# A change to a kernel

A Trainium2 kernel in raw Bass for eight cores. Each change is traced through the code before it is run; then its result is given, and at the end why.

## The inputs

From the reference program:

~~~python
D_MODEL = 1024
BATCH = 16
SEQ = 2048
DEPTH = 1
N_META = 16
POOL_WIDTH = 512
POOL_WINDOWS = (2, 4, 8, 16)
POOL_GROUP = POOL_WIDTH // len(POOL_WINDOWS)
HEAD_DIM = 64
N_HEADS = 8
N_KV_HEADS = 2
Q_PER_KV = N_HEADS // N_KV_HEADS
ATTN_WIDTH = N_HEADS * HEAD_DIM
KV_WIDTH = N_KV_HEADS * HEAD_DIM
WINDOW = 128
BLOCK = 128
ROT_DIM = HEAD_DIM // 4
ROPE_THETA = 500000.0
MIX_WIDTH = POOL_WIDTH + ATTN_WIDTH
IN_WIDTH = POOL_WIDTH + ATTN_WIDTH + 2 * KV_WIDTH
N_GROUPS = 4
EXPERTS_PER_GROUP = 4
N_EXPERTS = N_GROUPS * EXPERTS_PER_GROUP
TOP_K = 2
D_EXPERT = 256
EPS = 1e-6
NEG_INF = -1e30
kernel_name = "hymba_pool_swa_sink_hmoe"
def setup_inputs(seed: int = 0) -> dict:
    key = jax.random.key(seed)
    ks = jax.random.split(key, 20)
    f32 = jnp.float32
    n = lambda k, shape, s: jax.random.normal(k, shape, f32) * s
    return {
        "x": n(ks[0], (BATCH, SEQ, D_MODEL), 1.0),
        "meta_tokens": n(ks[1], (N_META, D_MODEL), 1.0),
        "attn_norm_gain": 1.0 + n(ks[2], (DEPTH, D_MODEL), 0.02),
        "w_in": n(ks[3], (DEPTH, D_MODEL, IN_WIDTH), D_MODEL ** -0.5),
        "w_pool": n(ks[4], (DEPTH, len(POOL_WINDOWS), POOL_GROUP, POOL_GROUP), POOL_GROUP ** -0.5),
        "pool_scale": 1.0 + n(ks[5], (DEPTH, POOL_WIDTH), 0.02),
        "q_norm_gain": 1.0 + n(ks[6], (DEPTH, HEAD_DIM), 0.02),
        "k_norm_gain": 1.0 + n(ks[7], (DEPTH, HEAD_DIM), 0.02),
        "attn_sinks": n(ks[8], (DEPTH, N_HEADS), 0.5),
        "w_out": n(ks[9], (DEPTH, MIX_WIDTH, D_MODEL), MIX_WIDTH ** -0.5),
        "ffn_norm_gain": 1.0 + n(ks[10], (DEPTH, D_MODEL), 0.02),
        "w_group_router": n(ks[11], (DEPTH, D_MODEL, N_GROUPS), D_MODEL ** -0.5),
        "w_expert_router": n(ks[12], (DEPTH, D_MODEL, N_EXPERTS), D_MODEL ** -0.5),
        "w_gate": n(ks[13], (DEPTH, N_EXPERTS, D_MODEL, D_EXPERT), D_MODEL ** -0.5),
        "w_up": n(ks[14], (DEPTH, N_EXPERTS, D_MODEL, D_EXPERT), D_MODEL ** -0.5),
        "w_down": n(ks[15], (DEPTH, N_EXPERTS, D_EXPERT, D_MODEL), D_EXPERT ** -0.5),
    }
~~~

## The kernel

This version passes the check below. Parts that the changes do not touch are left out, as marked.

~~~python
import math
import contextlib
import numpy as np
import concourse.bass as bass
import concourse.mybir as mybir
from concourse.bass_utils import run_bass_kernel_spmd
F32 = mybir.dt.float32
BF16 = mybir.dt.bfloat16
I32 = mybir.dt.int32
ALU = mybir.AluOpType
AF = mybir.ActivationFunctionType
AX = mybir.AxisListType
D = 1024
SEQ = 2048
NSEQ = 2
NT = 32
NE = 16
NTT = NSEQ * SEQ // 128
# ... lines 19 to 24 stand in the diff
CLB = (1, 2, 3, 3, 3, 1)
WROW = 8 * 512 + 2 * 1024
POOLW = (2, 4, 8, 16)
# ... lines 28 to 36 left out
        self.name, self.banks, self.base, self.left = name, banks, None, 0
        self.free_at = 0.0
        self.accs = []
class Tracker:
# ... lines 41 to 70 left out
    def sem(self, key):
        if key not in self.sems:
            self.sems[key] = self.stack.enter_context(self.nc.semaphore("s_" + key))
            self.cnt[key] = 0
        return self.sems[key]
    def op(self, eng, fn, r=(), w=(), dma=None, cost=300.0, nb=0.0, ps=()):
        o = Op()
        o.eng, o.fn, o.r, o.w, o.dma = eng, fn, tuple(r), tuple(w), dma
        o.deps, o.sig, o.sigval, o.blk = [], dma is not None, 0, self.blk
        o.cost, o.nb, o.ps, o.end, o.known = cost, nb, tuple(ps), None, None
        for p in o.ps:
            p.left += 1
        if self.cur is not None:
            self.step_ops.setdefault(self.cur, []).append(o)
        else:
            self.ops.append(o)
        return o
# ... lines 88 to 212 left out
    def flush(self, place=False):
# ... lines 214 to 223 left out
        for o in ops:
            if o.sig:
                key = o.dma or o.eng
                self.sem(key)
# ... lines 228 to 250 left out
        with self.nc.Block() as blk:
            for eng in engs:
                def body(e, eng=eng):
                    dmakeys = []
                    for o in ops:
                        if o.eng != eng:
                            continue
                        for key, val in todo[id(o)]:
                            e.wait_ge(self.sems[key], val)
                        ins = o.fn(e)
                        if o.sig:
                            ins.then_inc(self.sems[o.dma or o.eng], 16 if o.dma else 1)
# ... lines 263 to 265 left out
                    for key in dmakeys:
                        if know.get(key, 0) < self.cnt[key]:
                            e.wait_ge(self.sems[key], self.cnt[key])
# ... lines 269 to 271 left out
def build_nc():
    nc = bass.Bass("TRN2", target_bir_lowering=False)
    dr = {}
    def din(name, shape):
        dr[name] = nc.dram_tensor(name, list(shape), F32, kind="ExternalInput").ap()
# ... lines 277 to 280 left out
    din("w_pool", (4, 128, 128))
    din("pscale", (1, 512))
    din("qg", (1, 64))
    din("kg", (1, 64))
    din("sinks", (1, 8))
    din("w_out", (D, D))
# ... lines 287 to 298 stand in the diff
        def sb(name, shape, dt=F32):
            return st.enter_context(nc.sbuf_tensor(name, list(shape), dt))
        ident = sb("ident", [128, 128], BF16)
# ... lines 302 to 308 stand in the diff
                def sb1(name, shape, dt=F32):
                    return s1.enter_context(nc.sbuf_tensor("p1_" + name, list(shape), dt))
                psum = s1.enter_context(nc.psum_tensor("p1_ps", [128, 4096], F32))
                def P(fn, r=(), w=(), cost=300.0, **kw):
                    return T.op("pool", fn, r=r, w=w, cost=cost, **kw)
                def V(fn, r=(), w=(), cost=300.0, **kw):
                    return T.op("dve", fn, r=r, w=w, cost=cost, **kw)
                def A(fn, r=(), w=(), cost=300.0, **kw):
                    return T.op("act", fn, r=r, w=w, cost=cost, **kw)
                def E(fn, r=(), w=(), cost=300.0, **kw):
                    return T.op("pe", fn, r=r, w=w, cost=cost, **kw)
                def load(dst, src, key, w, r=(), kb=64, nb=0.0, **kw):
                    T.op("sp", lambda e: e.dma_start(out=dst, in_=src, **kw), r=r, w=w, dma=key,
                         cost=2000.0 + kb * 5.0, nb=nb)
# ... lines 323 to 339 left out
                SG = sb1("SG", [128, 17, 10, 16])
                um = sb1("um", [128, 512], BF16)
                vm = sb1("vm", [128, 128], BF16)
# ... lines 343 to 358 stand in the diff
                xt = [sb1("xt%d" % i, [128, 1024]) for i in range(5)]
                junk = [sb1("junk%d" % i, [128, 1024], BF16) for i in range(2)]
                xb = [sb1("xb%d" % i, [128, 1024], BF16) for i in range(2)]
# ... lines 362 to 372 left out
                PTm = [sb1("PTm%d" % i, [128, 512], BF16) for i in range(2)]
                rD = [sb1("rD%d" % i, [128, 2, 4]) for i in range(2)]
# ... lines 375 to 386 stand in the diff
                    p = PT("%s%d" % (name, nps[0]), banks)
                    return p, "ps_" + p.name
                def f32of(p, lo, hi):
# ... lines 390 to 399 stand in the diff
                        load(dst(stg[s_]), src, "L_stg%d_%d" % (s_, j), ks, kb=kb)
                    cast(stg[s_], ["stg%d_%d" % (s_, j) for j in range(2)])
                def xload(lt, nb=0.0):
                    s5 = (lt + 1) % 5
                    load(xt[s5][:], dr["x"][lt * 128:(lt + 1) * 128, :], "D_xt%d" % s5, ["xt%d" % s5], kb=512, nb=nb)
                P(lambda e: e.memset(xt[0][:], 0.0), w=["xt0"], cost=960.0)
# ... lines 406 to 488 left out
                for g, w_ in enumerate(POOLW):
# ... lines 490 to 508 left out
                    P(lambda e, ph=ph, w_=w_: e.affine_select(out=ph, in_=ph, pattern=[[-1, 16]], compare_op=ALU.is_ge,
                                                              fill=0.0, base=w_ - 17, channel_multiplier=1), r=[k3], w=[k3])
                    V(lambda e, g=g, ph=ph: e.tensor_copy(out=Pm[0:16, g, :], in_=ph[0:16, :]), r=[k3, "Pm"], w=["Pm"])
                H1SET = ["identf", "pf0", "pf1"] + ["pg%d" % g for g in range(4)] + ["ph%d" % g for g in range(4)]
# ... lines 513 to 534 stand in the diff
                wop = mb
                wplb = xb[1][:, 0:512]
                wplT = xb[1][:, 512:1024]
                def fold_weights():
                    def cast(t, ks):
                        V(lambda e: e.tensor_copy(out=wplb, in_=t[:, 0:512]), r=ks, w=["xb1"], cost=500.0)
                    stage([(lambda t: t[:, 0:512].rearrange("p (g d) -> p g d", g=4), dr["w_pool"].rearrange("g c d -> c g d"))],
                          cast, 256)
                    p, kp = pt("wt", 1)
                    def tr(e):
                        for g in range(4):
                            ins = e.transpose(out=bf16of(p, g * 128, (g + 1) * 128), in_=wplb[:, g * 128:(g + 1) * 128], identity=ident[:])
# ... lines 547 to 552 left out
                    for g in range(4):
                        def cast(t, ks, g=g):
                            A(lambda e: e.activation(out=wop[g % 2][:], in_=t[:, 0:1024], func=AF.Copy), r=ks, w=["mb%d" % (g % 2)],
                              cost=1050.0)
                        stage([(lambda t: t[:, 0:1024], dr["w_out"][g * 128:(g + 1) * 128, :])], cast, 512)
                        q, kq = pt("wf", 2)
                        def mm(e, g=g, q=q):
                            for nh in range(2):
# ... lines 561 to 567 stand in the diff
                        def cast(t, ks, hl=hl):
                            A(lambda e: e.activation(out=woa[:, hl, :], in_=t[:, 0:1024], func=AF.Copy), r=ks, w=["woa%d" % hl],
                              cost=1050.0)
                        stage([(lambda t: t[0:64, 0:1024], dr["w_out"][512 + hl * 64:512 + (hl + 1) * 64, :]),
                               (lambda t: t[64:128, 0:1024], dr["w_out"][512 + (4 + hl) * 64:512 + (5 + hl) * 64, :])], cast, 256)
                    load(fgb[:], dr["fg"].partition_broadcast(128), "L_fgb", ["fgb"], kb=512)
# ... lines 574 to 611 left out
                        def f(e):
                            for k in range(8):
                                ins = e.matmul(dst(), lhsT=xT[s2][:, k, :], rhs=win[:, k, lo:hi], start=(k == 0), stop=(k == 7))
                            return ins
# ... lines 616 to 662 left out
                def stageB(a, gt, first):
# ... lines 664 to 679 left out
                        def f(e):
                            for g in range(2):
                                pr = slice(g * 64, (g + 1) * 64)
                                ins = e.matmul(f32of(q, g * 512, (g + 1) * 512), lhsT=keys[pr, 512:640], rhs=qc[pr, 0:512],
                                               start=True, stop=True)
                            return ins
# ... lines 686 to 729 left out
                    def ty(e):
                        for b in range(4):
                            ins = e.transpose(out=bf16of(t, b * 128, (b + 1) * 128), in_=yt[s2][:, b * 128:(b + 1) * 128],
                                              identity=ident[:])
                        return ins
# ... lines 735 to 741 stand in the diff
                        def f(e):
                            for nh in range(2):
                                cs = slice(nh * 512, (nh + 1) * 512)
                                for j in range(4):
                                    js = slice(j * 128, (j + 1) * 128)
                                    ins = e.matmul(f32of(p, nh * 512, nh * 512 + 512), lhsT=(yT if att else mixT)[s2][:, js],
                                                   rhs=(woa if att else wpf)[:, j, cs], start=(not att and j == 0),
# ... lines 749 to 772 stand in the diff
                    kmt = "mTt%d" % s2
                    V(lambda e: e.tensor_copy(out=mTt[s2][:].rearrange("p k t -> p (k t)"), in_=bf16of(q, 0, 1024)), r=[kq], w=[kmt],
                      ps=[q], cost=700.0)
                    u, ku = pt("rt", 1)
                    def rt_(e):
                        for k in range(8):
                            ins = e.matmul(f32of(u, 0, 20), lhsT=mTt[s2][:, k, :], rhs=wr[:, k, :], start=(k == 0), stop=(k == 7))
# ... lines 780 to 783 left out
                def route(g0, n):
# ... lines 785 to 819 left out
                    t1, tab3, p6, ga, gb = c(77, 78), c(78, 81), c(82, 88), c(88, 90), c(90, 92)
                    TT(w1, den, gprob, ALU.mult)
                    TT(w2, w1, aa, ALU.mult)
                    TT(s4, oh1, oh2, ALU.add)
                    RV(lambda e: e.tensor_scalar(out=nn, in0=s4[:, :, 0:3:2], scalar1=-1.0, scalar2=1.0, op0=ALU.mult, op1=ALU.add))
                    TT(p6[:, :, 0:3], s4[:, :, 0:1].to_broadcast([128, n, 3]), s4[:, :, 1:4], ALU.mult)
                    TT(p6[:, :, 3:4], s4[:, :, 1:2], s4[:, :, 3:4], ALU.mult)
# ... lines 827 to 857 stand in the diff
                    TT(tab3[:, :, 0:1], t1, oh1[:, :, 0:1], ALU.add)
                    TT(tab3[:, :, 2:3], t1, oh1[:, :, 0:1], ALU.add)
                    RV(lambda e: e.tensor_scalar(out=tab3[:, :, 1:2], in0=tab3[:, :, 0:1], scalar1=-1.0, scalar2=1.0, op0=ALU.mult,
# ... lines 861 to 900 stand in the diff
                    stageB(lt + 1, lt, first=(lt % TPS == 0))
# ... lines 902 to 909 stand in the diff
                def sb1(name, shape, dt=F32):
                    return s1.enter_context(nc.sbuf_tensor("e_" + name, list(shape), dt))
                psum = s1.enter_context(nc.psum_tensor("e_ps", [128, 4096], F32))
                def P(fn, r=(), w=(), cost=300.0, **kw):
                    return T.op("pool", fn, r=r, w=w, cost=cost, **kw)
                def V(fn, r=(), w=(), cost=180.0, **kw):
                    return T.op("dve", fn, r=r, w=w, cost=cost, **kw)
                def A(fn, r=(), w=(), cost=300.0, **kw):
                    return T.op("act", fn, r=r, w=w, cost=cost, **kw)
                def E(fn, r=(), w=(), cost=300.0, **kw):
                    return T.op("pe", fn, r=r, w=w, cost=cost, **kw)
                NM, NY = 5, 3
                regs = {}
                def limit(e, v):
                    if v not in regs:
                        regs[v] = e.to_reg(v)
                    return dict(bounds_check=regs[v], oob_is_err=False)
                wbuf = [[sb1("w%s%d" % (n, i), [128, WROW], BF16) for i in range(NLANE)] for n in "ab"]
                mhb = [sb1("mhb%d" % i, [128, MROW]) for i in range(NM)]
                mTt = [sb1("mTt%d" % i, [128, 8, 128], BF16) for i in range(3)]
                sg = [sb1("sg%d" % i, [128, 2, 256]) for i in range(3)]
                hid = [sb1("hid%d" % i, [128, 2, 256], BF16) for i in range(3)]
                hidT = [sb1("hidT%d" % i, [128, 4, 128], BF16) for i in range(3)]
# ... lines 933 to 940 stand in the diff
                utmp = sb1("utmp", [128, NJ, NCL])
                dAB = [sb1("d" + n, [128, NCL]) for n in "AB"]
# ... lines 943 to 953 stand in the diff
                    p = PT("%s%d" % (name, nps[0]), banks)
                    return p, "eps_" + p.name
                def f32of(p, lo, hi):
# ... lines 957 to 963 stand in the diff
                cnt, nuf, bse, pm = sc[:, 0, :], sc[:, 1, :], sc[:, 4, :], sc[:, 5, :]
                cum = [sc[:, 2, :], sc[:, 3, :]]
                k = "sc"
                def SV(fn, **kw):
                    V(fn, r=[k], w=[k], **kw)
# ... lines 969 to 974 left out
                src = 0
                for sh in (1, 2, 4, 8, 16):
                    a_, b_ = cum[src], cum[1 - src]
                    SV(lambda e, a_=a_, b_=b_, sh=sh: e.tensor_copy(out=b_[:, 0:sh], in_=a_[:, 0:sh]))
                    SV(lambda e, a_=a_, b_=b_, sh=sh: e.tensor_tensor(out=b_[:, sh:NCL], in0=a_[:, sh:NCL], in1=a_[:, 0:NCL - sh],
# ... lines 980 to 1009 stand in the diff
                    kx = "x%d" % x
                    seq = [4 * (c // 6) + cl[c % 6] for c in range(NCL)]
                    seq.append(seq[-1])
                    for c in range(NCL):
                        P(lambda e, c=c, d=d, v=float(seq[c + 1] - seq[c]): e.memset(d[:, c:c + 1], v), w=["d%d_%d" % (x, c)], cost=60.0)
# ... lines 1015 to 1019 left out
                    P(lambda e, sm=sm: e.memset(sm[:], 0.0), w=[kx + "s"], cost=100.0)
                    for l in range(NLANE):
                        lo, hi = l * SEGL, min((l + 1) * SEGL, NJ)
                        V(lambda e, sm=sm, ex_=ex_, lo=lo, hi=hi: e.tensor_tensor(
                            out=sm[:, lo + 1:hi], in0=ex_[:, lo + 1:hi], in1=ex_[:, lo:hi - 1], op=ALU.is_equal),
# ... lines 1025 to 1031 stand in the diff
                        out=ex_[:, 0:NJ], in0=sm[:, 0:NJ], scalar=65536.0, in1=ex_[:, 0:NJ], op0=ALU.mult, op1=ALU.add),
# ... lines 1033 to 1039 stand in the diff
                    wt = [wbuf[x][l] for x in range(2)]
                    first = t % SEGL == 0
                    for x in range(2):
                        T.op("pool", lambda e, x=x: e.indirect_dma_start(
                            out=wt[x][:, :], out_offset=None, in_=wscr,
                            in_offset=bass.IndirectOffsetOnAxis(ap=widx[x][:, t:t + 1], axis=0), **({} if first else limit(e, NE * 128 - 1))),
                            r=["widx%d" % x], w=[kw[x]], dma="G_w%d_%d" % (x, l), cost=8000.0)
                    km = "mhb%d" % sm
                    T.op("pool", lambda e: e.indirect_dma_start(
                        out=mhb[sm][:, :], out_offset=None, in_=mh,
                        in_offset=bass.IndirectOffsetOnAxis(ap=toki[:, t:t + 1], axis=0),
# ... lines 1051 to 1113 left out
def kernel(x, meta_tokens, attn_norm_gain, w_in, w_pool, pool_scale, q_norm_gain, k_norm_gain,
# ... lines 1115 to 1122 left out
    for b in range(4):
        for gsel in range(2):
            h = gsel * 4 + b
# ... lines 1126 to 1131 stand in the diff
        "w_in": w_in_p,
        "w_pool": f(w_pool)[0],
        "pscale": f(pool_scale).reshape(1, 512),
        "qg": f(q_norm_gain).reshape(1, 64),
        "kg": f(k_norm_gain).reshape(1, 64),
        "sinks": f(attn_sinks).reshape(1, 8),
        "w_out": f(w_out)[0],
# ... lines 1139 to 1147 stand in the diff
    nc = _NC_CACHE["nc"]
    in_maps = []
    for c in range(ncores):
        m = dict(shared)
        m["x"] = np.ascontiguousarray(x[c * per:(c + 1) * per].reshape(per * SEQ, D))
# ... lines 1153 to 1155 left out
    return np.concatenate(outs, axis=0)
~~~

## The check

Each version is built for the chip and then run in the instruction-level simulator with its race detector on. The run must end, and the outputs must be finite and agree with the reference within bounds. A version can fail by a data race, a semaphore race, a deadlock, NaN or inf, wrong values, a read of memory that it has not written, or a refusal by the build. The simulator fills memory that was never written with NaN and refuses most reads of bytes that still belong to an earlier tile.

## Change 1, to the kernel above

~~~diff
--- before.py
+++ after.py
@@ -19,6 +19,7 @@
 NCL = 24
 NJ = (NSEQ * SEQ + NCL * 127) // 128
 NLANE = 4
+NMH = 6
 SEGL = -(-NJ // NLANE)
 MROW = 1552
 CLA = (0, 0, 0, 1, 2, 2)
@@ -287,12 +288,9 @@
     din("fg", (1, D))
     din("wgr", (D, 4))
     din("wer", (D, 16))
-    din("w_gate", (NE, D, 256))
-    din("w_up", (NE, D, 256))
-    din("w_down", (NE, 256, D))
+    din("w_exp", (NE * 128, WROW))
     out = nc.dram_tensor("out", [NSEQ * SEQ, D], F32, kind="ExternalOutput").ap()
     mh = nc.dram_tensor("mh", [NSEQ * SEQ, MROW], F32, kind="Internal").ap()
-    tab = nc.dram_tensor("tab", [NCL * NTT * 128, 2], BF16, kind="Internal").ap()
     wscr = nc.dram_tensor("wscr", [NE * 128, WROW], BF16, kind="Internal").ap()
     with contextlib.ExitStack() as st:
         T = Tracker(nc, st)
@@ -302,7 +300,11 @@
         tri = sb("tri", [128, 128], BF16)
         ones128 = sb("ones128", [128, 128], BF16)
         Acum = sb("Acum", [128, NTT + 1, NCL], BF16)
-        sent = sb("sent", [128, 256], BF16)
+        A24 = sb("A24", [128, NTT, NCL], BF16)
+        OR = sb("OR", [128, NTT, 128], BF16)
+        rkq = sb("rkq", [128, NTT])
+        tokc = sb("tokc", [128, NTT], BF16)
+        pio = sb("pio", [128, 1])
         def phase1():
             TPS = SEQ // 128
             with contextlib.ExitStack() as s1:
@@ -343,16 +345,14 @@
                 KTm = sb1("KTm", [128, 128], BF16)
                 Vm = sb1("Vm", [128, 2, 65], BF16)
                 LG = sb1("LG", [128, NTT, 20])
-                RB = sb1("RB", [128, 8, 96])
-                A24 = sb1("A24", [128, 8, NCL], BF16)
-                rkt = sb1("rkt", [128, 8, NCL])
-                cbase = sb1("cbase", [128, NCL])
-                slf = sb1("slf", [128, NTT])
-                sli = sb1("sli", [128, NTT], I32)
-                GT = sb1("GT", [128, NTT, 16])
-                tokc = sb1("tokc", [128, NTT, 2], BF16)
-                toki = sb1("toki", [128, NTT, 2], I32)
-                cbi = sb1("cbi", [128, NCL], I32)
+                RB = sb1("RB", [128, 4, 96])
+                rkt = sb1("rkt", [128, 4, NCL])
+                rkv = sb1("rkv", [128, 3, 4])
+                rki = sb1("rki", [128, 4], I32)
+                iori = sb1("iori", [128, 128], I32)
+                iorf = sb1("iorf", [128, 128], BF16)
+                pioi = sb1("pioi", [128, 1], I32)
+                tokci = sb1("tokci", [128, NTT], I32)
                 uring = [sb1("ur%d" % i, [128, 512], BF16) for i in range(3)]
                 vring = [sb1("vr%d" % i, [128, 2, 65], BF16) for i in range(3)]
                 qkring = [sb1("qkr%d" % i, [128, 640], BF16) for i in range(3)]
@@ -375,12 +375,11 @@
                 yt = [sb1("yt%d" % i, [128, 512], BF16) for i in range(2)]
                 yT = [sb1("yT%d" % i, [128, 512], BF16) for i in range(2)]
                 mixT = [sb1("mixT%d" % i, [128, 512], BF16) for i in range(2)]
-                mhs = [sb1("mhs%d" % i, [128, 1536]) for i in range(2)]
+                mhs = [sb1("mhs%d" % i, [128, MROW]) for i in range(NMH)]
                 h1t = [t[:, 512:1536] for t in mhs]
                 mb = [t[:, 0:512].bitcast(BF16) for t in mhs]
                 mTt = [sb1("mTt%d" % i, [128, 8, 128], BF16) for i in range(2)]
-                cstg = [sb1("cstg%d" % i, [128, 1024]) for i in range(3)]
-                wtile = [sb1("wtile%d" % i, [128, WROW], BF16) for i in range(2)]
+                stg = [mhs[3 + i][:, 0:1280] for i in range(3)]
                 nps = [0]
                 def pt(name, banks):
                     nps[0] += 1
@@ -390,10 +389,9 @@
                     return psum[:, p.base * 512 + lo:p.base * 512 + hi]
                 def bf16of(p, lo, hi):
                     return psum[:, p.base * 512:(p.base + 1) * 512].bitcast(BF16)[:, lo:hi]
-                stg = [wtile[i // 2][:, (i % 2) * 2560:(i % 2 + 1) * 2560].bitcast(F32) for i in range(4)]
                 sgi = [0]
                 def stage(parts, cast, kb):
-                    s_ = sgi[0] % 4
+                    s_ = sgi[0] % 3
                     sgi[0] += 1
                     for j, (dst, src) in enumerate(parts):
                         ks = ["stg%d_%d" % (s_, i) for i in ((j,) if len(parts) == 2 else (0, 1))]
@@ -513,22 +511,14 @@
                 H1SET2 = ["ang", "tA", "tB", "angi", "sinT", "cosT", "nsinT", "mq", "mk"]
                 P(lambda e: e.memset(ones128[:], 1.0), w=["ones128"])
                 P(lambda e: e.memset(Acum[:, 0, :], 0.0), w=["Acum"])
-                P(lambda e: e.memset(GT[:], 0.0), w=["GT"])
-                identv = sb1("identv", [128, 128], I32)
-                P(lambda e: e.iota(identv[:], pattern=[[1, 128]], base=0, channel_multiplier=0), w=["identv"])
-                P(lambda e: e.memset(sent[:], 0.0), w=["sent"])
-                P(lambda e: e.memset(sent[:].rearrange("p (r c) -> p r c", c=2)[:, :, 0:1], float(NTT)), r=["sent"], w=["sent"])
-                P(lambda e: e.iota(toki[:, :, 0], pattern=[[1, NTT]], base=0, channel_multiplier=0), w=["toki_a"])
-                P(lambda e: e.iota(toki[:, :, 1], pattern=[[0, NTT]], base=0, channel_multiplier=1), w=["toki_b"])
-                V(lambda e: e.tensor_copy(out=tokc[:], in_=toki[:]), r=["toki_a", "toki_b"], w=["tokc"])
-                V(lambda e: e.tensor_copy(out=sent[:].rearrange("p (r c) -> p r c", c=2)[:, :, 1], in_=identv[:]), r=["identv", "sent"], w=["sent"])
-                P(lambda e: e.iota(cbi[:], pattern=[[NTT * 128, NCL]], base=0, channel_multiplier=0), w=["cbi"])
-                V(lambda e: e.tensor_copy(out=cbase[:], in_=cbi[:]), r=["cbi"], w=["cbase"])
-                tabv = tab.rearrange("(k p r) c -> k p (r c)", p=128, r=128)
-                for k6 in range(NCL * NTT // 128):
-                    T.op("sp", lambda e, k6=k6: e.dma_start(out=tabv[k6], in_=sent[:]), r=["sent"], w=["tab%d" % k6],
-                         dma="Z_%d" % k6, cost=3000.0)
-                TABF = ["tab%d" % k6 for k6 in range(NCL * NTT // 128)]
+                for i in range(NMH):
+                    P(lambda e, i=i: e.memset(mhs[i][:, 1536:MROW], 0.0), w=["gate%d" % i], cost=100.0)
+                P(lambda e: e.iota(iori[:], pattern=[[1, 128]], base=0, channel_multiplier=0), w=["iori"])
+                P(lambda e: e.iota(pioi[:], pattern=[[0, 1]], base=0, channel_multiplier=1), w=["pioi"])
+                P(lambda e: e.iota(tokci[:], pattern=[[1, NTT]], base=0, channel_multiplier=0), w=["tokci"])
+                V(lambda e: e.tensor_copy(out=iorf[:], in_=iori[:]), r=["iori"], w=["iorf"])
+                V(lambda e: e.tensor_copy(out=pio[:], in_=pioi[:]), r=["pioi"], w=["pio"])
+                V(lambda e: e.tensor_copy(out=tokc[:], in_=tokci[:]), r=["tokci"], w=["tokc"])
                 P(lambda e: e.memset(tri[:], 1.0), w=["tri"])
                 P(lambda e: e.affine_select(out=tri[:], in_=tri[:], pattern=[[1, 128]], compare_op=ALU.is_gt,
                                             fill=0.0, base=0, channel_multiplier=-1), r=["tri"], w=["tri"])
@@ -561,7 +551,7 @@
                                 ins = e.matmul(f32of(q, nh * 512, (nh + 1) * 512), lhsT=wplT[:, g * 128:(g + 1) * 128],
                                                rhs=wop[g % 2][:, nh * 512:(nh + 1) * 512], start=True, stop=True)
                             return ins
-                        E(mm, r=["wplT", "mb%d" % (g % 2)], w=[kq], ps=[q], cost=600.0)
+                        E(mm, r=["wplT", "xb1", "mb%d" % (g % 2)], w=[kq], ps=[q], cost=600.0)
                         A(lambda e, g=g, q=q: e.activation(out=wpf[:, g, :], in_=f32of(q, 0, 1024), func=AF.Copy), r=[kq],
                           w=["wpf"], ps=[q], cost=1100.0)
                     for hl in range(4):
@@ -735,7 +725,7 @@
                     E(ty, r=["yt%d" % s2, "ident"], w=[kt, "ty_%d" % s2, "yT%d" % s2], ps=[t], cost=320.0)
                     V(lambda e: e.tensor_copy(out=yT[s2][:], in_=bf16of(t, 0, 512)), r=[kt], w=["yT%d" % s2], ps=[t], cost=430.0)
                 def stageC(a, gtt):
-                    s2, s3, s5 = a % 2, a % 3, a % 5
+                    s2, s3, s5, s6 = a % 2, a % 3, a % 5, gtt % NMH
                     kx = "xt%d" % s5
                     p, kp = pt("wo", 2)
                     def wo(att):
@@ -749,24 +739,23 @@
                                                    stop=(att and j == 3))
                             return ins
                         return f
-                    E(wo(False), r=["mixT%d" % s2, "wpf", "ty_%d" % s2], w=[kp, "h1t%d" % s2, "mb%d" % s2], ps=[p], cost=1760.0)
+                    E(wo(False), r=["mixT%d" % s2, "wpf", "ty_%d" % s2], w=[kp, "h1t%d" % s6, "mb%d" % s6], ps=[p], cost=1760.0)
                     E(wo(True), r=["yT%d" % s2, kp] + WOA, w=[kp + "b"], ps=[p], cost=1760.0)
-                    ky = "h1t%d" % s2
-                    V(lambda e: e.tensor_tensor(out=h1t[s2][:], in0=f32of(p, 0, 1024), in1=xt[s5][:], op=ALU.add),
-                      r=[kp + "b", kx], w=[ky] + (H1SET if a == 2 else H1SET2 if a == 1 else []), ps=[p], cost=1250.0)
+                    ky = "h1t%d" % s6
+                    V(lambda e: e.tensor_tensor(out=h1t[s6][:], in0=f32of(p, 0, 1024), in1=xt[s5][:], op=ALU.add),
+                      r=[kp + "b", kx], w=[ky] + (H1SET if gtt == 0 else H1SET2 if gtt == 1 else ["stg%d_%d" % (gtt - 3, j) for j in range(2)] if 3 <= gtt < 6 else []), ps=[p], cost=1250.0)
                     r0 = gtt * 128
                     ss, rstd = st_[s3][:, 4:5], st_[s3][:, 5:6]
                     kss, krs = "sC%d" % s3, "rsC%d" % s3
-                    A(lambda e: e.activation(out=junk[1][:], in_=h1t[s2][:], func=AF.Square, accum_out=ss), r=[ky], w=[kss, "junk1"], cost=1250.0)
+                    A(lambda e: e.activation(out=junk[1][:], in_=h1t[s6][:], func=AF.Square, accum_out=ss), r=[ky], w=[kss, "junk1"], cost=1250.0)
                     rstd_chain(ss, 1.0 / D, rstd, kss, krs)
-                    kmb = "mb%d" % s2
-                    V(lambda e: e.scalar_tensor_tensor(out=mb[s2][:], in0=h1t[s2][:], scalar=rstd, in1=fgb[:], op0=ALU.mult,
+                    kmb = "mb%d" % s6
+                    V(lambda e: e.scalar_tensor_tensor(out=mb[s6][:], in0=h1t[s6][:], scalar=rstd, in1=fgb[:], op0=ALU.mult,
                                                        op1=ALU.mult), r=[ky, krs, "fgb"], w=[kmb], cost=1290.0)
-                    T.op("sp", lambda e: e.dma_start(out=mh[r0:r0 + 128, 0:1536], in_=mhs[s2][:]), r=[ky, kmb], dma="S_mhs%d" % s2, cost=5500.0)
                     q, kq = pt("tm", 1)
                     def t3(e):
                         for k in range(8):
-                            ins = e.transpose(out=bf16of(q, k * 128, (k + 1) * 128), in_=mb[s2][:, k * 128:(k + 1) * 128],
+                            ins = e.transpose(out=bf16of(q, k * 128, (k + 1) * 128), in_=mb[s6][:, k * 128:(k + 1) * 128],
                                               identity=ident[:])
                         return ins
                     E(t3, r=[kmb, "ident"], w=[kq, "mTt%d" % s2], ps=[q], cost=600.0)
@@ -827,31 +816,33 @@
                     TT(p6[:, :, 4:5], s4[:, :, 2:3], s4[:, :, 3:4], ALU.mult)
                     TT(p6[:, :, 5:6], s4[:, :, 1:2], s4[:, :, 2:3], ALU.mult)
                     gk = "%d" % g0
-                    V(lambda e: e.tensor_tensor(out=A24[:, 0:n, :].rearrange("p t (g k) -> p t g k", g=4),
+                    An = A24[:, g0:g0 + n, :]
+                    V(lambda e: e.tensor_tensor(out=An.rearrange("p t (g k) -> p t g k", g=4),
                                                 in0=goh.unsqueeze(3).to_broadcast([128, n, 4, 6]),
-                                                in1=p6.unsqueeze(2).to_broadcast([128, n, 4, 6]), op=ALU.mult), r=[k], w=["A24"], cost=370.0)
-                    for i in range(n):
-                        V(lambda e, i=i: e.tensor_tensor(out=Acum[:, g0 + i + 1, :], in0=Acum[:, g0 + i, :], in1=A24[:, i, :],
-                                                         op=ALU.add), r=["A24", "Acum"], w=["Acum"], cost=180.0)
+                                                in1=p6.unsqueeze(2).to_broadcast([128, n, 4, 6]), op=ALU.mult), r=[k], w=["A" + gk],
+                      cost=270.0)
+                    for i in range(g0, g0 + n):
+                        V(lambda e, i=i: e.tensor_tensor(out=Acum[:, i + 1, :], in0=Acum[:, i, :], in1=A24[:, i, :], op=ALU.add),
+                          r=["A" + gk, "Acum"], w=["Acum"], cost=180.0)
                     q, kq = pt("rk", 1)
                     def rk(e):
-                        e.matmul(f32of(q, 0, n * NCL), lhsT=tri[:], rhs=A24[:, 0:n, :].rearrange("p t c -> p (t c)"),
-                                 start=True, stop=False)
+                        e.matmul(f32of(q, 0, n * NCL), lhsT=tri[:], rhs=An.rearrange("p t c -> p (t c)"), start=True, stop=False)
                         return e.matmul(f32of(q, 0, n * NCL), lhsT=ones128[:],
                                         rhs=Acum[:, g0:g0 + n, :].rearrange("p t c -> p (t c)"), start=False, stop=True)
-                    E(rk, r=["A24", "Acum", "tri", "ones128"], w=[kq], ps=[q], cost=350.0)
+                    E(rk, r=["A" + gk, "Acum", "tri", "ones128"], w=[kq, "rkt"], ps=[q], cost=250.0)
                     V(lambda e: e.tensor_tensor(out=rkt[:, 0:n, :], in0=f32of(q, 0, n * NCL).rearrange("p (t c) -> p t c", c=NCL),
-                                                in1=cbase[:].unsqueeze(1).to_broadcast([128, n, NCL]), op=ALU.add),
-                      r=[kq, "cbase"], w=["rkt"], ps=[q], cost=350.0)
-                    V(lambda e: e.tensor_tensor(out=rkt[:, 0:n, :], in0=rkt[:, 0:n, :], in1=A24[:, 0:n, :], op=ALU.mult),
-                      r=["rkt", "A24"], w=["rkt"], cost=350.0)
-                    V(lambda e: e.tensor_reduce(out=slf[:, g0:g0 + n], in_=rkt[:, 0:n, :], axis=AX.X, op=ALU.add),
-                      r=["rkt"], w=["slf" + gk], cost=350.0)
-                    V(lambda e: e.tensor_copy(out=sli[:, g0:g0 + n], in_=slf[:, g0:g0 + n]), r=["slf" + gk], w=["sli" + gk], cost=150.0)
-                    for i in range(g0, g0 + n):
-                        T.op("pool", lambda e, i=i: e.indirect_dma_start(
-                            out=tab, out_offset=bass.IndirectOffsetOnAxis(ap=sli[:, i:i + 1], axis=0),
-                            in_=tokc[:, i, :], in_offset=None), r=["sli" + gk, "tokc"] + TABF, dma="X_%d" % (i % 8), cost=3000.0)
+                                                in1=An, op=ALU.mult), r=[kq, "A" + gk], w=["rkt"], ps=[q], cost=300.0)
+                    V(lambda e: e.tensor_reduce(out=rkv[:, 0, 0:n], in_=rkt[:, 0:n, :], axis=AX.X, op=ALU.add),
+                      r=["rkt"], w=["rk0"], cost=250.0)
+                    V(lambda e: e.tensor_scalar(out=rkv[:, 1, 0:n], in0=rkv[:, 0, 0:n], scalar1=-63.5, scalar2=1.0 / 128, op0=ALU.add,
+                                                op1=ALU.mult), r=["rk0"], w=["rk1"], cost=180.0)
+                    V(lambda e: e.tensor_copy(out=rki[:, 0:n], in_=rkv[:, 1, 0:n]), r=["rk1"], w=["rki"], cost=180.0)
+                    V(lambda e: e.tensor_copy(out=rkq[:, g0:g0 + n], in_=rki[:, 0:n]), r=["rki"], w=["rkq" + gk], cost=180.0)
+                    V(lambda e: e.scalar_tensor_tensor(out=rkv[:, 2, 0:n], in0=rkq[:, g0:g0 + n], scalar=-128.0, in1=rkv[:, 0, 0:n],
+                                                       op0=ALU.mult, op1=ALU.add), r=["rkq" + gk, "rk0"], w=["rk2"], cost=180.0)
+                    V(lambda e: e.tensor_tensor(out=OR[:, g0:g0 + n, :], in0=iorf[:].unsqueeze(1).to_broadcast([128, n, 128]),
+                                                in1=rkv[:, 2, 0:n].unsqueeze(2).to_broadcast([128, n, 128]), op=ALU.is_equal),
+                      r=["rk2", "iorf"], w=["OR" + gk], cost=150.0 * n)
                     TT(t1, nn[:, :, 1:2], oh1[:, :, 1:2], ALU.mult)
                     TT(t1, t1, oh1[:, :, 2:3], ALU.add)
                     TT(t1, t1, nn[:, :, 0:1], ALU.mult)
@@ -861,40 +852,24 @@
                                                  op1=ALU.add))
                     TT(ga, tab3[:, :, 0:2], w1.to_broadcast([128, n, 2]), ALU.mult)
                     TT(gb, tab3[:, :, 1:3], w2.to_broadcast([128, n, 2]), ALU.mult)
-                    V(lambda e: e.tensor_tensor(out=GT[:, g0:g0 + n, 0:2], in0=ga, in1=gb, op=ALU.add), r=[k, "GT"], w=["GT" + gk])
-                    T.op("sp", lambda e: e.dma_start(
-                        out=mh[g0 * 128:(g0 + n) * 128, 1536:MROW].rearrange("(t p) c -> p t c", p=128), in_=GT[:, g0:g0 + n, :]),
-                        r=["GT", "GT" + gk], dma="S_GT" + gk, cost=3000.0)
-                PIECES = [("g", 0), ("u", 0), ("g", 1), ("u", 1), ("d", 0), ("d", 1)]
+                    for i in range(n):
+                        s6 = (g0 + i) % NMH
+                        V(lambda e, i=i, s6=s6: e.tensor_tensor(out=mhs[s6][:, 1536:1538], in0=ga[:, i, :], in1=gb[:, i, :], op=ALU.add),
+                          r=[k], w=["gate%d" % s6], cost=130.0)
+                        r0 = (g0 + i) * 128
+                        T.op("sp", lambda e, s6=s6, r0=r0: e.dma_start(out=mh[r0:r0 + 128, :], in_=mhs[s6][:]),
+                             r=["h1t%d" % s6, "mb%d" % s6, "gate%d" % s6], dma="S_mhs%d" % s6, cost=5500.0)
                 def conv(k, nb):
-                    e_, pi = divmod(k, 6)
-                    kind, hh = PIECES[pi]
-                    s_ = k % 3
-                    key = "cstg%d" % s_
-                    wt = wtile[e_ % 2]
-                    kwt = "wtile%d" % (e_ % 2)
-                    if kind in ("g", "u"):
-                        src = dr["w_gate" if kind == "g" else "w_up"][e_, hh * 512:(hh + 1) * 512, :].rearrange("(k p) f -> p k f", p=128)
-                        load(cstg[s_][:].rearrange("p (k f) -> p k f", k=4), src, "D_" + key, [key], kb=512, nb=nb)
-                        off = 0 if kind == "g" else 256
-                        dst = wt[:, 0:4096].rearrange("p (k f) -> p k f", k=8)[:, hh * 4:(hh + 1) * 4, off:off + 256]
-                        sv = cstg[s_][:].rearrange("p (k f) -> p k f", k=4)
-                    else:
-                        load(cstg[s_][:], dr["w_down"][e_, hh * 128:(hh + 1) * 128, :], "D_" + key, [key], kb=512, nb=nb)
-                        dst = wt[:, 4096 + hh * 1024:4096 + (hh + 1) * 1024]
-                        sv = cstg[s_][:]
-                    first = ["stg%d_%d" % (2 * e_ + i, j) for i in range(2) for j in range(2)] if e_ < 2 else []
-                    A(lambda e: e.activation(out=dst, in_=sv, func=AF.Copy), r=[key], w=[kwt + kind + str(hh)] + first, cost=1050.0)
-                    if pi == 5:
-                        T.op("sp", lambda e: e.dma_start(out=wscr[e_ * 128:(e_ + 1) * 128, :], in_=wt[:]),
-                             r=[kwt + k_ + str(h) for k_ in "gud" for h in range(2)], dma="S_" + kwt, cost=8000.0)
-                BATCH = {8: 0, 16: 8, 24: 16, 28: 24, 31: 28, 32: 31}
+                    r0, c0 = (k // 3) * 128, (k % 3) * 2048
+                    T.op("pool", lambda e: e.dma_start(out=wscr[r0:r0 + 128, c0:c0 + 2048], in_=dr["w_exp"][r0:r0 + 128, c0:c0 + 2048]),
+                         w=["wscr%d" % (k % 4)], dma="C_%d" % (k % 4), cost=6000.0, nb=nb)
+                BATCH = {4: 0, 8: 4, 12: 8, 16: 12, 20: 16, 24: 20, 28: 24, 31: 28, 32: 31}
                 T0, TP = 45000.0, 13500.0
                 stageA(0, 0)
                 for lt in range(NTT):
                     t0 = T0 + TP * lt
                     if lt > 0:
-                        xload(lt, nb=t0 - 2.0 * TP)
+                        xload(lt, nb=t0 - 3.2 * TP)
                     stageA(lt + 1, 1 + lt % TPS, gt=lt)
                     if lt == 0:
                         fold_weights()
@@ -902,8 +877,9 @@
                     stageC(lt + 1, lt)
                     if lt + 1 in BATCH:
                         route(BATCH[lt + 1], lt + 1 - BATCH[lt + 1])
-                    for i in range(3):
-                        conv(3 * lt + i, t0 + TP * i / 3.0)
+                    if lt % 2 == 0:
+                        for i in range(3):
+                            conv(3 * lt // 2 + i, t0 + TP * 2 * i / 3.0)
                 T.flush(place=True)
         def experts():
             with contextlib.ExitStack() as s1:
@@ -933,8 +909,6 @@
                 ybuf = [sb1("ybuf%d" % i, [128, 1024]) for i in range(NY)]
                 sc = sb1("sc", [128, 6, NCL])
                 sci = sb1("sci", [128, NCL], I32)
-                pio_i = sb1("pio_i", [128, 1], I32)
-                pio = sb1("pio", [128, 1])
                 uio_i = sb1("uio_i", [128, NJ, NCL], I32)
                 uio = sb1("uio", [128, NJ, NCL])
                 ucmp = sb1("ucmp", [128, NJ, NCL])
@@ -943,11 +917,14 @@
                 ex = [sb1("ex" + n, [128, NJ + 1]) for n in "AB"]
                 same = [sb1("same" + n, [128, NLANE * SEGL]) for n in "AB"]
                 widx = [sb1("widx" + n, [128, NJ], I32) for n in "AB"]
-                rw = sb1("rw", [128, 4])
-                rwi = sb1("rwi", [128, 1], I32)
-                trow = sb1("trow", [128, 256], BF16)
-                tokf = sb1("tokf", [128, 128])
-                toki = sb1("toki", [128, 128], I32)
+                qm = sb1("qm", [128, NTT, NCL])
+                qt = sb1("qt", [128, NTT])
+                OQ = sb1("OQ", [128, NTT, NJ], BF16)
+                OV = sb1("OV", [128, NTT, 2, NJ], BF16)
+                p1 = sb1("p1", [128, 1])
+                p2 = sb1("p2", [128, 1])
+                tokf = sb1("tokf", [128, 2, NJ])
+                toki = sb1("toki", [128, NJ], I32)
                 nps = [0]
                 def pt(name, banks):
                     nps[0] += 1
@@ -957,7 +934,6 @@
                     return psum[:, p.base * 512 + lo:p.base * 512 + hi]
                 def bf16of(p, lo, hi):
                     return psum[:, p.base * 512:(p.base + 1) * 512].bitcast(BF16)[:, lo:hi]
-                P(lambda e: e.iota(pio_i[:], pattern=[[0, 1]], base=0, channel_multiplier=1), w=["pio_i"], cost=200.0)
                 P(lambda e: e.iota(uio_i[:], pattern=[[1, NJ], [0, NCL]], base=0, channel_multiplier=0), w=["uio_i"], cost=1500.0)
                 p, kp = pt("cn", 1)
                 E(lambda e: e.matmul(f32of(p, 0, NCL), lhsT=ones128[:], rhs=Acum[:, NTT, :], start=True, stop=True), w=[kp], ps=[p])
@@ -980,30 +956,41 @@
                                                                       op=ALU.add))
                     src = 1 - src
                 cumu = cum[src]
-                V(lambda e: e.tensor_copy(out=pio[:], in_=pio_i[:]), r=["pio_i"], w=["pio"])
-                V(lambda e: e.tensor_scalar(out=pm, in0=cumu, scalar1=pio[:], scalar2=None, op0=ALU.is_le), r=[k, "pio"], w=[k])
-                SV(lambda e: e.tensor_reduce(out=rw[:, 0:1], in_=pm, axis=AX.X, op=ALU.add))
-                SV(lambda e: e.tensor_tensor(out=bse, in0=pm, in1=nuf, op=ALU.mult))
-                SV(lambda e: e.tensor_reduce(out=rw[:, 1:2], in_=bse, axis=AX.X, op=ALU.add))
-                SV(lambda e: e.tensor_scalar(out=rw[:, 2:3], in0=rw[:, 0:1], scalar1=float(NTT), scalar2=pio[:], op0=ALU.mult, op1=ALU.add))
-                SV(lambda e: e.tensor_tensor(out=rw[:, 3:4], in0=rw[:, 2:3], in1=rw[:, 1:2], op=ALU.subtract))
-                V(lambda e: e.tensor_copy(out=rwi[:], in_=rw[:, 3:4]), r=[k], w=["rwi"])
-                P(lambda e: e.tensor_copy(out=trow[:], in_=sent[:]), w=["trow"], cost=400.0)
-                T.op("pool", lambda e: e.indirect_dma_start(
-                    out=trow[:], out_offset=None, in_=tab.rearrange("(k r) c -> k (r c)", r=128),
-                    in_offset=bass.IndirectOffsetOnAxis(ap=rwi[:], axis=0), **limit(e, NCL * NTT - 1)),
-                    r=["rwi", "trow"], w=["trow"], dma="G_trow", cost=3000.0)
+                SV(lambda e: e.tensor_tensor(out=bse, in0=cumu, in1=nuf, op=ALU.subtract))
+                V(lambda e: e.tensor_tensor(out=qm[:], in0=A24[:], in1=bse.unsqueeze(1).to_broadcast([128, NTT, NCL]), op=ALU.mult),
+                  r=[k], w=["qm"], cost=900.0)
+                V(lambda e: e.tensor_reduce(out=qt[:], in_=qm[:], axis=AX.X, op=ALU.add), r=["qm"], w=["qt"], cost=900.0)
+                V(lambda e: e.tensor_tensor(out=qt[:], in0=qt[:], in1=rkq[:], op=ALU.add), r=["qt"], w=["qt"])
+                V(lambda e: e.tensor_copy(out=uio[:], in_=uio_i[:]), r=["uio_i"], w=["uio"], cost=900.0)
+                V(lambda e: e.tensor_scalar(out=p1[:], in0=pio[:], scalar1=1.0, scalar2=None, op0=ALU.add), w=["p1"])
+                V(lambda e: e.tensor_scalar(out=p2[:], in0=pio[:], scalar1=float(NSEQ * SEQ + 1), scalar2=None, op0=ALU.add), w=["p2"])
                 q, kq = pt("tt", 1)
-                def tt(e):
-                    tv = trow[:].rearrange("p (r c) -> p r c", c=2)
-                    e.transpose(out=bf16of(q, 0, 128), in_=tv[:, :, 0], identity=ident[:])
-                    return e.transpose(out=bf16of(q, 128, 256), in_=tv[:, :, 1], identity=ident[:])
-                E(tt, r=["trow"], w=[kq], ps=[q])
-                V(lambda e: e.tensor_copy(out=tokf[:], in_=bf16of(q, 128, 256)), r=[kq], w=["tokf"], ps=[q])
-                V(lambda e: e.scalar_tensor_tensor(out=tokf[:], in0=bf16of(q, 0, 128), scalar=128.0, in1=tokf[:], op0=ALU.mult,
-                                                   op1=ALU.add), r=[kq, "tokf"], w=["tokf"], ps=[q])
-                V(lambda e: e.tensor_copy(out=toki[:], in_=tokf[:]), r=["tokf"], w=["toki"])
-                V(lambda e: e.tensor_copy(out=uio[:], in_=uio_i[:]), r=["uio_i"], w=["uio"], cost=900.0)
+                for h in range(2):
+                    hs_ = slice(h * NTT // 2, (h + 1) * NTT // 2)
+                    V(lambda e, hs_=hs_: e.tensor_tensor(
+                        out=OQ[:, hs_, :], in0=uio[:, :, 0].unsqueeze(1).to_broadcast([128, NTT // 2, NJ]),
+                        in1=qt[:, hs_].unsqueeze(2).to_broadcast([128, NTT // 2, NJ]), op=ALU.is_equal),
+                      r=["uio", "qt"], w=["OQ%d" % h], cost=1000.0)
+                    V(lambda e, hs_=hs_: e.tensor_scalar(out=OV[:, hs_, 0, :], in0=OQ[:, hs_, :], scalar1=p1[:], scalar2=None, op0=ALU.mult),
+                      r=["OQ%d" % h, "p1"], w=["OVa%d" % h], cost=600.0)
+                    V(lambda e, hs_=hs_: e.tensor_tensor(out=OV[:, hs_, 1, :], in0=OQ[:, hs_, :],
+                                                         in1=tokc[:, hs_].unsqueeze(2).to_broadcast([128, NTT // 2, NJ]), op=ALU.mult),
+                      r=["OQ%d" % h], w=["OVb%d" % h], cost=1000.0)
+                    def tt(e, h=h):
+                        for i in range(h * NTT // 2, (h + 1) * NTT // 2):
+                            ins = e.matmul(f32of(q, 0, 2 * NJ), lhsT=OR[:, i, :], rhs=OV[:, i, :, :].rearrange("p a b -> p (a b)"),
+                                           start=(i == 0), stop=(i == NTT - 1))
+                        return ins
+                    E(tt, r=["OVa%d" % h, "OVb%d" % h], w=[kq], ps=[q], cost=2000.0)
+                V(lambda e: e.tensor_scalar(out=tokf[:, 0, :], in0=f32of(q, 0, NJ), scalar1=0.0, scalar2=p2[:], op0=ALU.is_equal,
+                                            op1=ALU.mult), r=[kq, "p2"], w=["tokf0"], ps=[q])
+                V(lambda e: e.tensor_tensor(out=tokf[:, 0, :], in0=f32of(q, 0, NJ), in1=tokf[:, 0, :], op=ALU.add), r=[kq, "tokf0"],
+                  w=["tokf0"], ps=[q])
+                V(lambda e: e.tensor_scalar(out=tokf[:, 1, :], in0=f32of(q, NJ, 2 * NJ), scalar1=128.0, scalar2=-1.0, op0=ALU.mult,
+                                            op1=ALU.add), r=[kq], w=["tokf1"], ps=[q])
+                V(lambda e: e.tensor_tensor(out=tokf[:, 0, :], in0=tokf[:, 0, :], in1=tokf[:, 1, :], op=ALU.add), r=["tokf0", "tokf1"],
+                  w=["tokf0"])
+                V(lambda e: e.tensor_copy(out=toki[:], in_=tokf[:, 0, :]), r=["tokf0"], w=["toki"])
                 V(lambda e: e.tensor_tensor(out=ucmp[:], in0=cumu.unsqueeze(1).to_broadcast([128, NJ, NCL]), in1=uio[:], op=ALU.is_le),
                   r=[k, "uio"], w=["ucmp"], cost=1500.0)
                 for x, (cl, d, ex_, sm, wi) in enumerate(zip((CLA, CLB), dAB, ex, same, widx)):
@@ -1025,7 +1012,7 @@
                           r=[kx + "e", kx + "s"], w=[kx + "s"], cost=100.0)
                     V(lambda e, ex_=ex_, s0=128.0 * seq[0]: e.tensor_scalar(
                         out=ex_[:, 0:NJ], in0=ex_[:, 0:NJ], scalar1=128.0, scalar2=pio[:], op0=ALU.mult, op1=ALU.add),
-                      r=["pio", kx + "e", kx + "s"], w=[kx + "e"])
+                      r=[kx + "e", kx + "s"], w=[kx + "e"])
                     V(lambda e, ex_=ex_, s0=128.0 * seq[0]: e.tensor_scalar(
                         out=ex_[:, 0:NJ], in0=ex_[:, 0:NJ], scalar1=s0, scalar2=None, op0=ALU.add), r=[kx + "e"], w=[kx + "e"])
                     V(lambda e, ex_=ex_, sm=sm: e.scalar_tensor_tensor(
@@ -1033,7 +1020,8 @@
                       r=[kx + "e", kx + "s"], w=[kx + "e"])
                     V(lambda e, ex_=ex_, wi=wi: e.tensor_copy(out=wi[:], in_=ex_[:, 0:NJ]), r=[kx + "e"], w=["widx%d" % x])
                 for i in range(NM):
-                    V(lambda e, i=i: e.memset(mhb[i][:], 0.0), w=["mhb%d" % i], cost=900.0)
+                    A(lambda e, i=i: e.activation(out=mhb[i][:], in_=uio[:].rearrange("p a b -> p (a b)")[:, 0:1].to_broadcast([128, MROW]),
+                                                  func=AF.Copy, scale=0.0), r=["uio"], w=["mhb%d" % i], cost=1500.0)
                 def tile(n, t):
                     l, sm, s3, sy = t // SEGL, n % NM, n % 3, n % NY
                     kw = ["w%d_%d" % (x, l) for x in range(2)]
@@ -1126,6 +1114,9 @@
             perm.extend(range(512 + h * 64, 512 + (h + 1) * 64))
     cols = list(range(512)) + perm + list(range(1024, 1280))
     w_in_p = np.ascontiguousarray(w_in0[:, cols])
+    gu = [f(w)[0].reshape(NE, 8, 128, 256).transpose(0, 2, 1, 3) for w in (w_gate, w_up)]
+    dn = f(w_down)[0].reshape(NE, 2, 128, D).transpose(0, 2, 1, 3).reshape(NE * 128, 2 * D)
+    w_exp = np.ascontiguousarray(np.concatenate([np.concatenate(gu, axis=3).reshape(NE * 128, 8 * 512), dn], axis=1))
     shared = {
         "meta": f(meta_tokens),
         "ag": f(attn_norm_gain).reshape(1, D),
@@ -1139,9 +1130,7 @@
         "fg": f(ffn_norm_gain).reshape(1, D),
         "wgr": f(w_group_router)[0],
         "wer": f(w_expert_router)[0],
-        "w_gate": f(w_gate)[0],
-        "w_up": f(w_up)[0],
-        "w_down": f(w_down)[0],
+        "w_exp": w_exp,
     }
     if "nc" not in _NC_CACHE:
         _NC_CACHE["nc"] = build_nc()
~~~

### Trace

1. Hunks in order.
- `NMH = 6` is added.
- Inputs `w_gate`, `w_up`, `w_down` become `w_exp` (2048 x 6144). DRAM `tab` is removed.
- Persistent SBUF loses `sent` and gains `A24`, `OR`, `rkq`, `tokc`, `pio`.
- Phase-1 tiles: `RB` and `rkt` shrink to 4 tokens-tiles. `GT`, `sli`, `cstg` and `wtile` go. `mhs` becomes six slots of 1552 columns, and `stg` aliases `mhs[3..5]`.
- Constants: gate memsets and iotas replace the fill of `tab`.
- `fold_weights`: `mm` also reads `xb1`.
- `stageC`: slot `s6 = gtt % 6`; the store moves out.
- `route`: rank, quotient, remainder, `OR`; gates go into `mhs`, then one store per tile.
- `conv`: DRAM-to-DRAM casting DMAs on `C_0..C_3`. `BATCH`, the `nb` of `xload` and the `conv` loop change.
- Experts: the token table comes from one-hot matmuls; `mhb` is cleared on ACT.
- Host: `w_exp` is built.

2. Does `conv` cover all of `wscr`? It runs for lt = 0, 2, ..., 30, with `k = 3*lt//2 + i`: 0, 1, 2, then 3, 4, 5, at lt=16 24..26, last 45, 46, 47. `r0 = (k//3)*128` ends at 1920, and `c0` is 0, 2048 or 4096. WROW is 4096+2048 = 6144 = 3*2048. Full cover, each piece once. The cast from F32 to BF16 is issued from pool; the Trainium skill's DMA page ties casts to SWDGE, so it is legal. Neither side is PSUM.

3. Could two DMAs on one `C_` semaphore overlap? Pieces k and k+4 both write key `wscr%d` with k%4, so the second waits for the first to reach its full count. The experts' gathers name no `wscr` key. The end of `body` closes this: `for key in dmakeys: ... e.wait_ge(self.sems[key], self.cnt[key])`. Phase 1 ends only after all four counts are full.

4. Host layout. `gu` is (16,128,8,256) each, joined on axis 3: for each k, 256 gate columns then 256 up columns. The removed code put gate at `off` 0 and up at 256 of 512. `dn` is (16,128,2,1024), flattened to 2048 columns, matching 4096 + hh*1024. Same image.

5. Slot life in `mhs`. Routes are (0,4), (4,4), ..., (24,4), (28,3), (31,1); n never exceeds the 4 of `RB`, `rkt`, `rkv`. Tile 6 takes slot 0 after route(0,4) has traced the store of tile 0. Tile 10 takes slot 4 after route(4,4). Tile 31 takes slot 1; tile 25 was stored at route(24,4). The store reads `h1t`, `mb` and `gate` keys. Rewriters name them: the E op writes `h1t%d` and `mb%d`, the gate add writes `gate%d`. So each overwrite waits for `S_mhs%d`, and only one DMA at a time counts on that semaphore. Columns 1538:1552 hold the initial memset, so the full-row store reads no unwritten byte.

6. Do staging loads collide with real rows? `stg` is `mhs[3 + i][:, 0:1280]`. Slots 3, 4, 5 are first written as rows by the `h1t` add at gtt 3, 4, 5, which names `stg%d_%d` with gtt-3 = 0, 1, 2, both halves. The `mb` write follows through key `h1t`. `fold_weights` is traced at lt=0, before those. `H1SET` moves from a==2 (old slot 0) to gtt==0 (slot 0), and `H1SET2` from a==1 (old slot 1) to gtt==1 (slot 1). Both follow the buffer. Where those scratch views are made is left out.

7. `wop[g % 2]` uses `mb0` and `mb1`, not in `stg`. gtt 0's `mb[0]` write names `mb0`, so it waits for `mm`. `wplT` lies in `xb[1]`, and `mm` now reads `xb1`, so a later write of that buffer waits for it.

8. Rank arithmetic. `tri` is strict and `Acum` holds counts up to 32, exact in bf16; the PSUM sum is fp32. (rank-63.5)/128: rank 0 gives -0.496, 127 gives 0.496, 128 gives 0.504, 4095 gives 31.496. Under round-to-nearest the quotients are 0, 0, 1, 31; truncation would break them. The Trainium skill does not say how the cast rounds; the half-offset is built for nearest. The remainder lies in 0..127, exact in bf16 for `iorf`.

9. Token table. `bse = cumu - nuf` is the first tile of a class, so `qt` is the global tile index, below NJ = 7144//128 = 55. `OV` holds p+1 (at most 128) and i (at most 31), exact in bf16. One token matches each (r, j), so the PSUM result is p+1 and i. Real: (p+1) + 128i - 1 = 128i+p. Empty: 0 + 4097+r - 1 = 4096+r, outside the 4096 tokens, as the removed sentinel was. The output is 110 fp32 columns, inside one bank. `start` is true only at i=0 and `stop` at i=31 across both halves; no other matmul is put in that tile between them.

10. New reads without keys in experts: `A24`, `rkq`, `tokc`, `OR`, `pio`. All are fully written in phase 1: routes cover tiles 0..31, and iotas fill the rest. The phase-1 block ends before these. Inside experts, `uio` is written before `OQ`, `ucmp` and the ACT clear, each reading key `uio`; `p1`, `p2`, `qt` are likewise named. The ACT clear multiplies a finite 0 by 0.0, so `mhb` is finite before out-of-range rows are skipped.

11. Space, experts, bytes per partition. `wbuf` 98304, `mhb` 31040, `mTt` 6144, `sg` 6144, `hid` and `hidT` 6144, `ybuf` 12288: 160064. `sc`, `sci` 672; four [NJ,NCL] arrays 21120; `dAB`, `ex`, `same`, `widx` 1528: 183384. New `qm` 3072, `qt` 128, `OQ` 3520, `OV` 7040, `p1`/`p2` 8, `tokf` 440, `toki` 220: 197812. Persistent: `ident`, `tri`, `ones128` 768, `Acum` 1584, `A24` 1536, `OR` 8192, `rkq` 128, `tokc` 64, `pio` 4: 12276. Total 210088. The Trainium skill's SBUF page gives about 208 KiB usable, about 212800, leaving about 2700, above rounding of the small tensors. Phase 1 drops about 43072 and adds about 35848, so it shrinks.

12. Engines: new DVE operands read at most one PSUM tensor each, pool touches none, and PE inputs are bf16 SBUF. Lambdas bind i, s6, r0, h and `hs_` by default; others are function locals.

13. Weighing. No fault has been found. The riskiest new access is the reuse of `mhs[3..5]` as staging and then rows, closed by the `stg%d_%d` keys in the `h1t` write. Residual doubt lies in the cast's rounding, the margin of about 2700 bytes and unprinted aliases. The forecast is a pass.

Verdict before the run: it passes the check (chance of passing: 84 in 100).

### Result

The version passed the check. It also gave the right result on a Trainium2 chip.

## Why change 1 passed

A near version failed with a data race:

~~~text
RaceCondition: Single-core race (core 0)
WRITE(p1_xb1) without proper synchronization with prior op READ(p1_xb1) which is PE instruction #70, but this WRITE is only synchronized with PE instructions through #60.
Prior Instruction I-3705 :  PE Matmult out=[dt.float32@p1_ps_set+2560:[[4096, 128], [1, 512]]] in=[dt.bfloat16@p1_mhs0_set+512:[[3104, 128], [1, 512]], dt.bfloat16@p1_xb1_set+512:[[1024, 128], [1, 128]]] start_tensor_calc=True stop_tensor_calc=True tile_size=(128, 128) tile_position=(0, 0)  update:S[s_pe]++1
Current Instruction I-869 : DVE TensorCopy out=[dt.bfloat16@p1_xb1_set:[[1024, 128], [1, 1024]]] in=[dt.float32@p1_xt3_set:[[1024, 128], [1, 1024]]]  update:S[s_dve]++1
~~~

From that version to this one:

~~~diff
--- before.py
+++ after.py
@@ -552,5 +552,5 @@
                                                rhs=wop[g % 2][:, nh * 512:(nh + 1) * 512], start=True, stop=True)
                             return ins
-                        E(mm, r=["wplT", "mb%d" % (g % 2)], w=[kq], ps=[q], cost=600.0)
+                        E(mm, r=["wplT", "xb1", "mb%d" % (g % 2)], w=[kq], ps=[q], cost=600.0)
                         A(lambda e, g=g, q=q: e.activation(out=wpf[:, g, :], in_=f32of(q, 0, 1024), func=AF.Copy), r=[kq],
                           w=["wpf"], ps=[q], cost=1100.0)
~~~

The weak point is an alias. `wplT = xb[1][:, 512:1024]` holds the transposed pool weights inside `xb[1]`, but `Tracker` is told of accesses by key, and "wplT" and "xb1" are different strings. A later write that names only "xb1" therefore sees no reader in a fold matmul that lists only "wplT".

The near version had that list. Its message pairs a PE read of `p1_xb1` at element 512, 128 columns, with a DVE TensorCopy from `p1_xt3` over all 1024 columns of `p1_xb1`. Offset 512 is g=0. The right operand at `p1_mhs0` plus 512 and the output at 2560 make it the nh=1 matmul. The copy was ordered with PE only through #60, and the read is #70.

With `r=["wplT", "xb1", "mb%d" % (g % 2)]`, each fold matmul is a reader of "xb1", so the copy must wait for it. The deciding rule comes from the code's key scheme; the message gives the pair.

The kernel before the change also lacked "xb1" here and passed. Likely its schedule made DVE wait on a later PE count first; the placement code is left out. The message's race is real by the key scheme: no printed key of the near version orders the pair, and the detector found no wait that does. The near version on a chip: not run.

The trace in hindsight. The forecast was right. Step 7 decided it: it named the alias and the added `xb1` read. Step 13 ranked the `mhs[3..5]` staging as the riskiest access, while the near version's run points to `xb[1]`. The space sum recounts to 210088 bytes, about 2700 below about 212800. The build settles that doubt, and the correct result on the simulator and on the chip supports the nearest rounding assumed in step 8. Step 3 leaned on left-out filling of `dmakeys`, step 6 on left-out scratch views, and step 9 on left-out lines that compute `nuf`.

To carry over. When a change shifts the schedule of a kernel whose dependencies are named by string keys, list every view that shares a buffer and check that each reader through a view also names the key that the buffer's next writer uses.
